# A change to a kernel

A Trainium2 kernel in Tile. Each change is traced through the code before it is run; then its result is given, and at the end why.

## The inputs

From the reference program:

~~~python
D_MODEL = 1024
BATCH = 1
SEQ = 2048
DEPTH = 1
CHUNK = 64
Q_BLOCK = 128
N_MIXERS = 2
EPS = 1e-6
NEG_INF = -1e30
N_MEM = 256
MEM_HEADS = 4
MEM_HEAD_DIM = 64
MEM_WIDTH = MEM_HEADS * MEM_HEAD_DIM
POOL_WINDOWS = (2, 4, 8, 16)
POOL_GROUPS = len(POOL_WINDOWS)
POOL_GROUP_DIM = 192
POOL_WIDTH = POOL_GROUPS * POOL_GROUP_DIM
MLA_HEADS = 6
QK_NOPE = 128
QK_ROPE = 64
V_HEAD = 128
Q_LORA = 384
KV_LORA = 256
MLA_WIDTH = MLA_HEADS * V_HEAD
ROPE_THETA = 10000.0
MIX_WIDTH = POOL_WIDTH + MEM_WIDTH
POOL_IN = POOL_WIDTH + MEM_WIDTH + MIX_WIDTH
MLA_IN = Q_LORA + KV_LORA + QK_ROPE + MEM_WIDTH + MIX_WIDTH
N_POOL_LAYERS = (DEPTH + N_MIXERS - 1) // N_MIXERS
N_MLA_LAYERS = DEPTH // N_MIXERS
kernel_name = "hybrid_pool_mla_memory_trunk"
_drawn_inputs = setup_inputs
def setup_inputs(seed: int = 0) -> dict:
    key = jax.random.key(seed)
    ks = jax.random.split(key, 20)
    f32 = jnp.float32
    def nrm(k, shape, fan_in):
        return jax.random.normal(k, shape, f32) * (fan_in ** -0.5)
    def gain(k, shape):
        return 1.0 + 0.02 * jax.random.normal(k, shape, f32)
    x = jax.random.normal(ks[0], (BATCH, SEQ, D_MODEL), f32)
    mem = jax.random.normal(ks[1], (BATCH, N_MEM, D_MODEL), f32)
    start = jax.random.randint(ks[2], (BATCH, 1), 0, 4096, dtype=jnp.int32)
    positions = (start + jnp.arange(SEQ, dtype=jnp.int32)[None, :]).astype(jnp.int32)
    return {
        "x": x,
        "mem": mem,
        "positions": positions,
        "norm_g": gain(ks[3], (DEPTH, D_MODEL)),
        "mem_norm_g": gain(ks[4], (D_MODEL,)),
        "w_mem_kv": nrm(ks[5], (DEPTH, D_MODEL, 2 * MEM_WIDTH), D_MODEL),
        "w_out": nrm(ks[6], (DEPTH, MIX_WIDTH, D_MODEL), MIX_WIDTH),
        "pool_w_in": nrm(ks[7], (N_POOL_LAYERS, D_MODEL, POOL_IN), D_MODEL),
        "pool_w_group": nrm(ks[8], (N_POOL_LAYERS, POOL_GROUPS, POOL_GROUP_DIM, POOL_GROUP_DIM), POOL_GROUP_DIM),
        "pool_scale": gain(ks[9], (N_POOL_LAYERS, POOL_WIDTH)),
        "mla_w_in": nrm(ks[10], (N_MLA_LAYERS, D_MODEL, MLA_IN), D_MODEL),
        "mla_q_norm_g": gain(ks[11], (N_MLA_LAYERS, Q_LORA)),
        "mla_w_uq": nrm(ks[12], (N_MLA_LAYERS, Q_LORA, MLA_HEADS * (QK_NOPE + QK_ROPE)), Q_LORA),
        "mla_kv_norm_g": gain(ks[13], (N_MLA_LAYERS, KV_LORA)),
        "mla_w_ukv": nrm(ks[14], (N_MLA_LAYERS, KV_LORA, MLA_HEADS * (QK_NOPE + V_HEAD)), KV_LORA),
        "final_norm_g": gain(ks[15], (D_MODEL,)),
    }
def setup_inputs(seed=0):
    import zlib
    import numpy as np
    out = dict(_drawn_inputs(seed))
    spreads = {}
    factors = {'norm_g': 5.063, 'mem_norm_g': 27.433, 'pool_scale': 21.235, 'final_norm_g': 8.17}
    for name, (base, spread) in spreads.items():
        noise = np.random.default_rng([zlib.crc32(name.encode()), seed]).standard_normal(out[name].shape)
        drawn = base * np.exp(spread * noise) if base else spread * noise
        out[name] = __import__('jax').numpy.asarray(drawn.astype(out[name].dtype))
    for name, factor in factors.items():
        out[name] = (out[name] * factor).astype(out[name].dtype)
    return out
~~~

## The kernel

This version passes the check below.

~~~python
from contextlib import ExitStack
import concourse.bass as bass
import concourse.tile as tile
from concourse import mybir
from concourse.masks import make_identity
from concourse._compat import with_exitstack
F32 = mybir.dt.float32
F32R = mybir.dt.float32r
BF16 = mybir.dt.bfloat16
AF = mybir.ActivationFunctionType
ALU = mybir.AluOpType
AX = mybir.AxisListType
P = 128
D = 1024
S = 2048
KT = D // P
BT = 512
NB = S // BT
QT = BT // P
NMEM = 256
GD = 192
NJ = 6
WINDOWS = (2, 4, 8, 16)
HALO = 16
EPS = 1e-6
def _split(nc, hi, lo, src, hi_eng):
    if hi_eng == "pool":
        nc.gpsimd.tensor_scalar(hi, src, 1.0, 1.0, ALU.mult, ALU.mult)
    elif hi_eng == "act":
        nc.scalar.copy(hi, src)
    else:
        nc.vector.tensor_copy(hi, src)
    nc.vector.tensor_tensor(out=lo, in0=src, in1=hi.bitcast(F32), op=ALU.subtract)
def _mm3(nc, ps, ahi, alo, bhi, blo, start, stop):
    nc.tensor.matmul(ps, lhsT=ahi, rhs=bhi, start=start, stop=False)
    nc.tensor.matmul(ps, lhsT=ahi, rhs=blo, start=False, stop=False)
    nc.tensor.matmul(ps, lhsT=alo, rhs=bhi, start=False, stop=stop)
@with_exitstack
def trunk(ctx, tc, x, xT, mem, memT, norm_g, mem_norm_g, w_mem, w_out, w_in, w_uT, w_g, p_scale, final_g,
          cinv, out):
    nc = tc.nc
    pool = lambda name, bufs, **kw: ctx.enter_context(tc.tile_pool(name=name, bufs=bufs, **kw))
    const = pool("const", 1)
    raw = pool("raw", 4)
    whl = pool("whl", 3)
    big = pool("big", 1)
    hp = pool("hp", 8)
    zp = pool("zp", 2)
    sgp = pool("sgp", 2)
    att = pool("att", 2)
    small = pool("small", 4)
    ps_mm = pool("ps_mm", 4, space=bass.MemoryType.PSUM)
    ps_s = pool("ps_s", 2, space=bass.MemoryType.PSUM)
    ps_t = pool("ps_t", 2, space=bass.MemoryType.PSUM)
    dram = pool("dram", 1, space=bass.MemoryType.DRAM)
    wga = hp.tile([P, D], F32, name="h")[:, :4 * GD].rearrange("p (l a e) -> p l a e", l=2, a=2)
    wgb = hp.tile([P, D], F32, name="h")[:, :2 * GD].rearrange("p (a e) -> p a e", a=2)
    psc = hp.tile([P, D], F32, name="h")[:, :4 * GD]
    wus = [big.tile([P, KT, BT], F32, name=n).rearrange("p k t -> p (k t)") for n in ("bh", "bl")]
    wus = [wus[k // 5][:, (k % 5) * 6 * P:(k % 5 + 1) * 6 * P].rearrange("p (g d) -> p g d", g=6) for k in range(KT)]
    for l in range(2):
        nc.sync.dma_start(out=wga[:, l], in_=w_g[l::2, 0:128, :].rearrange("g c e -> c g e"))
        if l == 0:
            nc.sync.dma_start(out=wus[0], in_=w_uT[0])
        nc.sync.dma_start(out=wgb[64 * l:64 * l + 64], in_=w_g[l::2, 128:192, :].rearrange("g c e -> c g e"))
    nc.sync.dma_start(out=psc, in_=p_scale.rearrange("(o f) -> o f", o=1).broadcast_to([P, 4 * GD]))
    for k in range(1, KT):
        nc.sync.dma_start(out=wus[k], in_=w_uT[k])
    w_z = dram.tile([NJ, P, KT, P], F32, name="w_z")
    for k in range(KT):
        zs = whl.tile([P, 4 * GD], F32, name="wlo")
        for l in range(2):
            ps = ps_mm.tile([P, 2, GD], F32, name="mm")
            r = slice(64 * l, 64 * l + 64)
            for a in range(2):
                nc.tensor.matmul(ps[:, a, :], lhsT=wus[k][:, 2 * a + l, :], rhs=wga[:, l, a, :], start=True, stop=False)
                nc.tensor.matmul(ps[:, a, :], lhsT=wus[k][r, 4 + a, :], rhs=wgb[r, a, :], start=False, stop=True)
            by_pair = lambda t: t.rearrange("p (a l e) -> p l a e", a=2, l=2)[:, l]
            nc.vector.tensor_tensor(out=by_pair(zs), in0=ps, in1=by_pair(psc), op=ALU.mult)
        nc.scalar.dma_start(out=w_z[:, :, k, :].rearrange("j p f -> p j f"), in_=zs.rearrange("p (j f) -> p j f", f=P))
    ident = const.tile([P, P], F32, name="ident")
    make_identity(nc, ident)
    gx = const.tile([P, KT], F32, name="gx")
    nc.scalar.dma_start(out=gx, in_=norm_g)
    half = const.tile([P, QT], F32, name="half")
    nc.vector.memset(half, -0.5)
    halo = const.tile([P, NJ, HALO], F32, name="halo")
    nc.vector.memset(halo, 0.0)
    def rstd_of(ssq, n):
        v = small.tile([P, QT], F32, name="var")
        nc.vector.tensor_scalar(v[:, :n], ssq, 1.0 / D, EPS, ALU.mult, ALU.add)
        r = small.tile([P, QT], F32, name="rstd")
        nc.gpsimd.tensor_tensor(out=r[:, :n], in0=v[:, :n], in1=half[:, :n], op=ALU.pow)
        return r
    def sum_sq(src, acc):
        n = src.shape[-1]
        junk = (small.tile([P, BT], BF16, name="junk", bufs=1) if n == BT else
                zp.tile([P, D], BF16, name="rbc", bufs=1))
        nc.scalar.activation(out=junk, in_=src, func=AF.Square, accum_out=acc)
    def bcast_cols(r, n, dst):
        ps = ps_t.tile([P, BT], F32, name="pt")
        for t in range(n):
            rb = small.tile([P, P], F32, name="rb", bufs=2)
            nc.vector.tensor_copy(rb, r[:, t:t + 1].broadcast_to([P, P]))
            nc.tensor.matmul(ps[:, t * P:(t + 1) * P], lhsT=rb, rhs=ident, start=True, stop=True)
        nc.vector.tensor_copy(dst, ps[:, :n * P])
    khi = const.tile([P, 2, 2, NMEM], F32R, name="khi")
    klo = const.tile([P, 2, 2, NMEM], F32R, name="klo")
    vhi = const.tile([P, 2, 2, GD], F32R, name="vhi")
    vlo = const.tile([P, 2, 2, GD], F32R, name="vlo")
    def memory():
        gm = const.tile([P, KT], F32, name="gm")
        nc.scalar.dma_start(out=gm, in_=mem_norm_g)
        ssm = small.tile([P, 2], F32, name="ssm", bufs=1)
        for t in range(2):
            mt = raw.tile([P, D], F32, name="raw")
            nc.sync.dma_start(out=mt, in_=mem[t * P:(t + 1) * P, :])
            sum_sq(mt, ssm[:, t:t + 1])
        rm = rstd_of(ssm, 2)
        rmb = att.tile([P, NMEM], F32, name="pr", bufs=3)
        bcast_cols(rm, 2, rmb)
        nc.vector.tensor_scalar_mul(rmb, rmb, 0.125)
        mts = []
        for c in range(2):
            mt = raw.tile([P, 4, NMEM], F32, name="raw")
            nc.sync.dma_start(out=mt, in_=memT[c])
            nc.vector.tensor_tensor(out=mt, in0=mt, in1=gm[:, 4 * c:4 * c + 4].unsqueeze(2).broadcast_to([P, 4, NMEM]),
                                    op=ALU.mult)
            mts.append(mt)
        pk = [ps_mm.tile([P, NMEM], F32, name="mm") for _ in range(4)]
        for c in range(4):
            wm = raw.tile([P, 2, BT], F32, name="raw")
            nc.sync.dma_start(out=wm, in_=w_mem[c])
            for kk in range(2):
                k = 2 * c + kk
                mk = mts[k // 4][:, k % 4, :]
                for p in range(2):
                    nc.tensor.matmul(pk[p], lhsT=wm[:, kk, p * P:(p + 1) * P], rhs=mk, start=k == 0, stop=k == KT - 1)
                for t in range(2):
                    nc.tensor.matmul(pk[2 + t], lhsT=mk[:, t * P:(t + 1) * P], rhs=wm[:, kk, NMEM:], start=k == 0,
                                     stop=k == KT - 1)
        for p in range(2):
            kf = att.tile([P, NMEM], F32, name="pr", bufs=3)
            nc.vector.tensor_tensor(out=kf, in0=pk[p], in1=rmb, op=ALU.mult)
            for h in range(2):
                r, o = slice(64 * h, 64 * h + 64), slice(64 - 64 * h, 128 - 64 * h)
                _split(nc, khi[r, p, h, :], klo[r, p, h, :], kf[r], "act")
                nc.scalar.dma_start(out=khi[o, p, h, :].bitcast(F32), in_=khi[r, p, h, :].bitcast(F32))
                nc.scalar.dma_start(out=klo[o, p, h, :].bitcast(F32), in_=klo[r, p, h, :].bitcast(F32))
        for v in (vhi, vlo):
            nc.vector.memset(v[:, :, :, 64:128].bitcast(F32), 0.0)
        for t in range(2):
            vf = att.tile([P, NMEM], F32, name="pr", bufs=3)
            nc.vector.tensor_scalar_mul(vf, pk[2 + t], rm[:, t:t + 1])
            src = vf.rearrange("p (a h d) -> p a h d", a=2, h=2)
            for h in range(2):
                o = slice(h * P, h * P + 64)
                _split(nc, vhi[:, t, :, o], vlo[:, t, :, o], src[:, :, h, :], "act")
    def load_w(src, shape):
        wr = raw.tile(shape, F32, name="raw")
        nc.sync.dma_start(out=wr, in_=src)
        hi = whl.tile(shape, F32R, name="whi")
        lo = whl.tile(shape, F32R, name="wlo")
        _split(nc, hi, lo, wr, "pool")
        return hi, lo
    def load_rows(b, t, ss):
        h = hp.tile([P, D], F32, name="h")
        nc.sync.dma_start(out=h, in_=x[b * BT + t * P:b * BT + (t + 1) * P, :])
        sum_sq(h, ss[:, t:t + 1])
        return h
    def row_scale(ss):
        rb = zp.tile([P, BT], F32, name="rbc", bufs=1)
        bcast_cols(rstd_of(ss, QT), QT, rb)
        return rb
    def prep_block(b, rb):
        xh = big.tile([P, KT, BT], F32R, name="xh")
        xl = big.tile([P, KT, BT], F32R, name="xl")
        for c in range(4):
            xr = raw.tile([P, 2, BT], F32, name="raw")
            nc.sync.dma_start(out=xr, in_=xT[b, :, 2 * c:2 * c + 2, :])
            for kk in range(2):
                k = 2 * c + kk
                xk = xr[:, kk, :]
                if b == 0 and kk == 1:
                    nc.gpsimd.tensor_scalar(xk, xk, gx[:, k:k + 1], 1.0, ALU.mult, ALU.mult)
                    nc.gpsimd.tensor_tensor(out=xk, in0=xk, in1=rb, op=ALU.mult)
                else:
                    nc.vector.scalar_tensor_tensor(out=xk, in0=xk, scalar=gx[:, k:k + 1], in1=rb, op0=ALU.mult,
                                                   op1=ALU.mult)
                _split(nc, xh[:, k, :], xl[:, k, :], xr[:, kk, :], "act")
        return xh, xl
    def block(b, hs, xh, xl):
        bh = big.tile([P, KT, BT], F32R, name="bh")
        bl = big.tile([P, KT, BT], F32R, name="bl")
        def project(src):
            hi, lo = load_w(src, [P, KT, P])
            ps = ps_mm.tile([P, BT], F32, name="mm")
            for k in range(KT):
                _mm3(nc, ps, hi[:, k, :], lo[:, k, :], xh[:, k, :], xl[:, k, :], k == 0, k == KT - 1)
            return ps
        def to_branch(prod, e, cols=slice(0, BT)):
            _split(nc, bh[:, e, cols], bl[:, e, cols], prod, "act")
        mq = att.tile([P, 2, 2, BT], F32R, name="mq", bufs=1)
        sg = {}
        y = {}
        probs = {}
        pts = {}
        def mem_query(p):
            ps = project(w_in[p])
            qh = att.tile([P, BT], F32R, name="qh", bufs=1)
            ql = att.tile([P, BT], F32R, name="ql", bufs=1)
            _split(nc, qh, ql, ps, "act")
            for h in range(2):
                r, o = slice(64 * h, 64 * h + 64), slice(64 - 64 * h, 128 - 64 * h)
                nc.scalar.dma_start(out=mq[r, p, h, :].bitcast(F32), in_=qh[r].bitcast(F32))
                nc.scalar.dma_start(out=mq[o, p, h, :].bitcast(F32), in_=ql[r].bitcast(F32))
        def gate(j):
            ps = project(w_in[2 + j])
            sg[j] = sgp.tile([P, BT], F32, name="sg" if j < NJ else "sgm")
            nc.scalar.activation(out=sg[j], in_=ps, func=AF.Silu)
        def pooled(j):
            ps = project(w_z[j])
            z = zp.tile([P, HALO + BT], F32, name="z")
            N = HALO + BT
            nc.scalar.copy(z[:, :HALO], halo[:, j, :])
            nc.scalar.copy(z[:, HALO:], ps)
            if b + 1 < NB:
                nc.scalar.copy(halo[:, j, :], z[:, BT:])
            g0, g1 = (P * j) // GD, (P * j + 64) // GD
            prev, off, sums = z, 0, {}
            for g in range(g1 + 1):
                step = 1 << g
                cur = zp.tile([P, N], F32, name="win", bufs=4)
                rows = slice(0, P) if g <= g0 else slice(64, P)
                a = off + step
                nc.gpsimd.tensor_tensor(out=cur[rows, a:], in0=prev[rows, a:], in1=prev[rows, off:N - step],
                                        op=ALU.add)
                prev, off = cur, a
                sums[g] = cur
            y[j] = z, sums
        def pooled_out(j):
            z, sums = y.pop(j)
            g0, g1 = (P * j) // GD, (P * j + 64) // GD
            yt = sums[g1][:, HALO:]
            for g, rr in ([(g0, slice(0, P))] if g0 == g1 else [(g0, slice(0, 64)), (g1, slice(64, P))]):
                if b == 0:
                    e = small.tile([P, HALO], F32, name="edge")
                    nc.vector.tensor_tensor(out=e[rr], in0=sums[g][rr, HALO:2 * HALO], in1=ci[rr, j, :], op=ALU.mult)
                nc.vector.scalar_tensor_tensor(out=yt[rr], in0=sums[g][rr, HALO:], scalar=1.0 / WINDOWS[g],
                                               in1=z[rr, HALO:], op0=ALU.mult, op1=ALU.subtract)
                if b == 0:
                    nc.vector.tensor_tensor(out=yt[rr, :HALO], in0=e[rr], in1=z[rr, HALO:2 * HALO], op=ALU.subtract)
            nc.vector.tensor_tensor(out=yt, in0=yt, in1=sg[j], op=ALU.mult)
            to_branch(yt, j)
        def scores(i):
            p, t = divmod(i, QT)
            ps = ps_s.tile([P, 2, NMEM], F32, name="sc")
            for h in range(2):
                c = slice(t * P, (t + 1) * P)
                nc.tensor.matmul(ps[:, h, :], lhsT=mq[:, p, h, c], rhs=khi[:, p, h, :], start=True, stop=False)
                nc.tensor.matmul(ps[:, h, :], lhsT=mq[:, p, h, c], rhs=klo[:, p, h, :], start=False, stop=True)
            nm = small.tile([P, 2], F32, name="nm")
            nc.vector.tensor_reduce(out=nm, in_=ps, axis=AX.X, op=ALU.max, negate=True)
            pr = att.tile([P, 2, NMEM], F32, name="pr", bufs=3)
            su = small.tile([P, 2], F32, name="su")
            for h in range(2):
                nc.scalar.activation(out=pr[:, h, :], in_=ps[:, h, :], func=AF.Exp, bias=nm[:, h:h + 1],
                                     accum_out=su[:, h:h + 1])
            rc = small.tile([P, 2], F32, name="rc")
            nc.vector.reciprocal(rc, su)
            for h in range(2):
                nc.vector.tensor_scalar_mul(pr[:, h, :], pr[:, h, :], rc[:, h:h + 1])
            probs[i] = pr
        def transposes(i):
            u, v = divmod(i, 2)
            if v == 0:
                pts[u] = (att.tile([P, 4, NMEM], F32R, name="pth", bufs=1), att.tile([P, 4, NMEM], F32R, name="ptl", bufs=1))
            pr = probs.pop(i)
            ps = ps_t.tile([P, 4, P], F32, name="pt")
            for h in range(2):
                for kt in range(2):
                    nc.tensor.transpose(ps[:, 2 * h + kt, :], pr[:, h, kt * P:(kt + 1) * P], ident)
            c = slice(v * P, (v + 1) * P)
            _split(nc, pts[u][0][:, :, c], pts[u][1][:, :, c], ps, "act")
        def mix_values(u):
            p, hf = divmod(u, 2)
            th, tl = pts.pop(u)
            ps = ps_mm.tile([P, NMEM], F32, name="mm")
            for h in range(2):
                for kt in range(2):
                    w = slice(64 * h, 64 * h + P)
                    n = 2 * h + kt
                    _mm3(nc, ps, vhi[:, kt, p, w], vlo[:, kt, p, w], th[:, n, :], tl[:, n, :], n == 0, n == 3)
            c = slice(hf * NMEM, (hf + 1) * NMEM)
            pm = sg[NJ + p][:, c]
            nc.vector.tensor_tensor(out=pm, in0=ps, in1=pm, op=ALU.mult)
            to_branch(pm, NJ + p, c)
        order = [("q", 0), ("q", 1), ("g", 6), ("g", 7)]
        for j in range(NJ - 1, -1, -1):
            order += [("z", j), ("g", j)]
        for s, (kind, j) in enumerate(order):
            if s == 2 and b == 0:
                memory()
            {"q": mem_query, "g": gate, "z": pooled}[kind](j)
            if s >= 6 and kind == "z":
                pooled_out(j + 1)
            if 0 <= s - 4 < 8:
                transposes(s - 4)
            if s >= 6 and s % 2 == 0 and s < 14:
                mix_values((s - 6) // 2)
            if 0 <= s - 2 < 8:
                scores(s - 2)
            if b + 1 < NB and s >= 11:
                if s == 11:
                    ss = small.tile([P, QT], F32, name="ss")
                    nxt = []
                if s < 15:
                    nxt.append(load_rows(b + 1, s - 11, ss))
                else:
                    rb = row_scale(ss)
        pooled_out(0)
        sso = small.tile([P, 2, QT], F32, name="sso", bufs=2)
        for dh in range(2):
            cols = slice(dh * BT, (dh + 1) * BT)
            pss = [ps_mm.tile([P, BT], F32, name="mm") for _ in range(QT)]
            for group in ((3,), (2,), (1, 0)):
                ws = {c: load_w(w_out[c, dh], [P, 2, BT]) for c in group}
                for t in range(QT):
                    tk = slice(t * P, (t + 1) * P)
                    for c in group:
                        for kk in (1, 0):
                            k = 2 * c + kk
                            _mm3(nc, pss[t], bh[:, k, tk], bl[:, k, tk], ws[c][0][:, kk, :], ws[c][1][:, kk, :],
                                 k == 7, k == 0)
            if dh == 0 and b + 1 < NB:
                nxt = nxt, *prep_block(b + 1, rb)
            for t in range(QT):
                nc.vector.tensor_tensor(out=hs[t][:, cols], in0=pss[t], in1=hs[t][:, cols], op=ALU.add)
                sum_sq(hs[t][:, cols], sso[:, dh, t:t + 1])
        for t in range(QT):
            st = small.tile([P, 1], F32, name="st")
            nc.vector.tensor_tensor(out=st, in0=sso[:, 0, t:t + 1], in1=sso[:, 1, t:t + 1], op=ALU.add)
            ro = rstd_of(st, 1)
            nc.vector.scalar_tensor_tensor(out=hs[t], in0=hs[t], scalar=ro[:, 0:1], in1=gf, op0=ALU.mult,
                                           op1=ALU.mult)
            nc.scalar.dma_start(out=out[b * BT + t * P:b * BT + (t + 1) * P, :], in_=hs[t])
        return nxt if b + 1 < NB else None
    ss0 = small.tile([P, QT], F32, name="ss")
    h0 = [load_rows(0, t, ss0) for t in range(QT)]
    prep = h0, *prep_block(0, row_scale(ss0))
    ci = const.tile([P, NJ, HALO], F32, name="ci")
    nc.scalar.dma_start(out=ci, in_=cinv)
    gf = const.tile([P, D], F32, name="gf")
    nc.scalar.dma_start(out=gf, in_=final_g.rearrange("(o d) -> o d", o=1).broadcast_to([P, D]))
    for b in range(NB):
        prep = block(b, *prep)
def kernel(**inputs):
    import numpy as np
    import concourse.bacc as bacc
    from concourse.bass_utils import run_bass_kernel_spmd as run
    a = {k: np.asarray(v) for k, v in inputs.items()}
    c = np.ascontiguousarray
    x = c(a["x"][0])
    w_in = a["pool_w_in"][0]
    pw = NJ * P
    def tiles(w):
        return w.reshape(KT, P, -1, P).transpose(2, 1, 0, 3)
    ut = w_in[:, :pw].T.reshape(4, GD, KT, P)
    ua = ut[:, :P].transpose(2, 1, 0, 3)
    ub = ut[:, P:].reshape(2, 2 * 64, KT, P).transpose(2, 1, 0, 3)
    rows = np.arange(P)[:, None] + P * np.arange(NJ)[None, :]
    win = np.asarray(WINDOWS, np.float32)[rows // GD]
    cnt = np.minimum(np.arange(1, HALO + 1, dtype=np.float32)[None, None, :], win[:, :, None])
    args = {
        "x": x,
        "xT": c(x.reshape(NB, BT, KT, P).transpose(0, 3, 2, 1)),
        "mem": c(a["mem"][0]),
        "memT": c(a["mem"][0].reshape(NMEM, 2, 4, P).transpose(1, 3, 2, 0)),
        "norm_g": c(a["norm_g"][0].reshape(KT, P).T),
        "mem_norm_g": c(a["mem_norm_g"].reshape(KT, P).T),
        "w_mem": c(a["w_mem_kv"][0].reshape(4, 2, P, 2 * NMEM).transpose(0, 2, 1, 3)),
        "w_out": c(a["w_out"][0].reshape(4, 2, P, 2, BT).transpose(0, 3, 2, 1, 4)),
        "w_in": c(tiles(w_in[:, pw:])),
        "w_uT": c(np.concatenate([ua, ub], axis=2)),
        "w_g": c(a["pool_w_group"][0]),
        "p_scale": c(a["pool_scale"][0]),
        "final_g": c(a["final_norm_g"]),
        "cinv": (1.0 / cnt).astype(np.float32),
    }
    nc = bacc.Bacc("TRN2", target_bir_lowering=False, num_devices=1)
    aps = {k: nc.dram_tensor(f"in_{k}", v.shape, mybir.dt.from_np(v.dtype), kind="ExternalInput").ap()
           for k, v in args.items()}
    aps["out"] = nc.dram_tensor("out_y", (S, D), F32, kind="ExternalOutput").ap()
    with tile.TileContext(nc) as tc:
        trunk(tc, **aps)
    r = run(nc, [{f"in_{k}": v for k, v in args.items()}], core_ids=[0])
    return r.results[0]["out_y"].reshape(1, S, D)
~~~

## The check

Each version is built for the chip and then run in the instruction-level simulator with its race detector on. The run must end, and the outputs must be finite and agree with the reference within bounds. A version can fail by a data race, a semaphore race, a deadlock, NaN or inf, wrong values, a read of memory that it has not written, or a refusal by the build. The simulator fills memory that was never written with NaN and refuses most reads of bytes that still belong to an earlier tile. Tile gives a tile its slot at its first write; tiles of one tag take their slots in the order in which the code first writes them, while other ready work may be reordered; a deadlock over slots is found when the kernel is built. The race detector takes semaphore waits and drains, with what follows from them, as order. Queue order serves between TensorE's matmuls and transposes, except in the row-tile case below; on another engine it does not order a compute instruction's write after an earlier compute instruction's read, whatever the distance. It also counts as data races, when nothing orders them, two engines on one PSUM bank and 32-partition quadrant, reads included; two matmuls from different row tiles of one tiling mode into one bank and quadrant; and two Pool instructions in which different Q7 cores both read or both write the same 16 partitions, the cores being counted from each operand's start partition. A wait on an engine's compute instruction covers its earlier compute instructions. Most reads of SBUF or PSUM bytes last written under another tensor's name are refused, padding included.

## Change 1, to the kernel above

~~~diff
--- before.py
+++ after.py
@@ -53,9 +53,9 @@
     ps_s = pool("ps_s", 2, space=bass.MemoryType.PSUM)
     ps_t = pool("ps_t", 2, space=bass.MemoryType.PSUM)
     dram = pool("dram", 1, space=bass.MemoryType.DRAM)
-    wga = hp.tile([P, D], F32, name="h")[:, :4 * GD].rearrange("p (l a e) -> p l a e", l=2, a=2)
-    wgb = hp.tile([P, D], F32, name="h")[:, :2 * GD].rearrange("p (a e) -> p a e", a=2)
-    psc = hp.tile([P, D], F32, name="h")[:, :4 * GD]
+    wga = whl.tile([P, D], F32, name="wlo")[:, :4 * GD].rearrange("p (l a e) -> p l a e", l=2, a=2)
+    wgb = whl.tile([P, D], F32, name="wlo")[:, :2 * GD].rearrange("p (a e) -> p a e", a=2)
+    psc = whl.tile([P, D], F32, name="wlo")[:, :4 * GD]
     wus = [big.tile([P, KT, BT], F32, name=n).rearrange("p k t -> p (k t)") for n in ("bh", "bl")]
     wus = [wus[k // 5][:, (k % 5) * 6 * P:(k % 5 + 1) * 6 * P].rearrange("p (g d) -> p g d", g=6) for k in range(KT)]
     for l in range(2):
@@ -68,7 +68,7 @@
         nc.sync.dma_start(out=wus[k], in_=w_uT[k])
     w_z = dram.tile([NJ, P, KT, P], F32, name="w_z")
     for k in range(KT):
-        zs = whl.tile([P, 4 * GD], F32, name="wlo")
+        zs = wus[k].rearrange("p g d -> p (g d)")
         for l in range(2):
             ps = ps_mm.tile([P, 2, GD], F32, name="mm")
             r = slice(64 * l, 64 * l + 64)
@@ -77,7 +77,7 @@
                 nc.tensor.matmul(ps[:, a, :], lhsT=wus[k][r, 4 + a, :], rhs=wgb[r, a, :], start=False, stop=True)
             by_pair = lambda t: t.rearrange("p (a l e) -> p l a e", a=2, l=2)[:, l]
             nc.vector.tensor_tensor(out=by_pair(zs), in0=ps, in1=by_pair(psc), op=ALU.mult)
-        nc.scalar.dma_start(out=w_z[:, :, k, :].rearrange("j p f -> p j f"), in_=zs.rearrange("p (j f) -> p j f", f=P))
+        nc.scalar.dma_start(out=w_z[:, :, k, :].rearrange("j p f -> p j f"), in_=wus[k])
     ident = const.tile([P, P], F32, name="ident")
     make_identity(nc, ident)
     gx = const.tile([P, KT], F32, name="gx")
@@ -98,7 +98,7 @@
                 zp.tile([P, D], BF16, name="rbc", bufs=1))
         nc.scalar.activation(out=junk, in_=src, func=AF.Square, accum_out=acc)
     def bcast_cols(r, n, dst):
-        ps = ps_t.tile([P, BT], F32, name="pt")
+        ps = ps_mm.tile([P, BT], F32, name="mm")
         for t in range(n):
             rb = small.tile([P, P], F32, name="rb", bufs=2)
             nc.vector.tensor_copy(rb, r[:, t:t + 1].broadcast_to([P, P]))
@@ -112,6 +112,29 @@
         gm = const.tile([P, KT], F32, name="gm")
         nc.scalar.dma_start(out=gm, in_=mem_norm_g)
         ssm = small.tile([P, 2], F32, name="ssm", bufs=1)
+        mhl = []
+        for c in range(2):
+            mt = raw.tile([P, 4, NMEM], F32, name="raw")
+            nc.sync.dma_start(out=mt, in_=memT[c])
+            mh, ml = (hp.tile([P, 4, NMEM], F32R, name="h") for _ in range(2))
+            for kk in range(4):
+                g = gm[:, 4 * c + kk:4 * c + kk + 1]
+                nc.scalar.mul(mh[:, kk, :], mt[:, kk, :], g)
+                nc.vector.scalar_tensor_tensor(out=ml[:, kk, :], in0=mt[:, kk, :], scalar=g,
+                                               in1=mh[:, kk, :].bitcast(F32), op0=ALU.mult, op1=ALU.subtract)
+            mhl.append((mh, ml))
+        pk = [pl.tile([P, NMEM], F32, name=n) for pl, n in ((ps_s, "sc"), (ps_t, "pt")) for _ in range(2)]
+        for c in range(4):
+            hi, lo = load_w(w_mem[c], [P, 2, BT])
+            for kk in range(2):
+                k = 2 * c + kk
+                mh, ml = (m[:, k % 4, :] for m in mhl[k // 4])
+                for p in range(2):
+                    w = slice(p * P, (p + 1) * P)
+                    _mm3(nc, pk[p], hi[:, kk, w], lo[:, kk, w], mh, ml, k == 0, k == KT - 1)
+                for t in range(2):
+                    w = slice(t * P, (t + 1) * P)
+                    _mm3(nc, pk[2 + t], mh[:, w], ml[:, w], hi[:, kk, NMEM:], lo[:, kk, NMEM:], k == 0, k == KT - 1)
         for t in range(2):
             mt = raw.tile([P, D], F32, name="raw")
             nc.sync.dma_start(out=mt, in_=mem[t * P:(t + 1) * P, :])
@@ -120,25 +143,6 @@
         rmb = att.tile([P, NMEM], F32, name="pr", bufs=3)
         bcast_cols(rm, 2, rmb)
         nc.vector.tensor_scalar_mul(rmb, rmb, 0.125)
-        mts = []
-        for c in range(2):
-            mt = raw.tile([P, 4, NMEM], F32, name="raw")
-            nc.sync.dma_start(out=mt, in_=memT[c])
-            nc.vector.tensor_tensor(out=mt, in0=mt, in1=gm[:, 4 * c:4 * c + 4].unsqueeze(2).broadcast_to([P, 4, NMEM]),
-                                    op=ALU.mult)
-            mts.append(mt)
-        pk = [ps_mm.tile([P, NMEM], F32, name="mm") for _ in range(4)]
-        for c in range(4):
-            wm = raw.tile([P, 2, BT], F32, name="raw")
-            nc.sync.dma_start(out=wm, in_=w_mem[c])
-            for kk in range(2):
-                k = 2 * c + kk
-                mk = mts[k // 4][:, k % 4, :]
-                for p in range(2):
-                    nc.tensor.matmul(pk[p], lhsT=wm[:, kk, p * P:(p + 1) * P], rhs=mk, start=k == 0, stop=k == KT - 1)
-                for t in range(2):
-                    nc.tensor.matmul(pk[2 + t], lhsT=mk[:, t * P:(t + 1) * P], rhs=wm[:, kk, NMEM:], start=k == 0,
-                                     stop=k == KT - 1)
         for p in range(2):
             kf = att.tile([P, NMEM], F32, name="pr", bufs=3)
             nc.vector.tensor_tensor(out=kf, in0=pk[p], in1=rmb, op=ALU.mult)
@@ -176,24 +180,31 @@
         xh = big.tile([P, KT, BT], F32R, name="xh")
         xl = big.tile([P, KT, BT], F32R, name="xl")
         for c in range(4):
-            xr = raw.tile([P, 2, BT], F32, name="raw")
+            xr = (raw if b else hp).tile([P, 2, BT], F32, name="raw" if b else "h")
             nc.sync.dma_start(out=xr, in_=xT[b, :, 2 * c:2 * c + 2, :])
             for kk in range(2):
                 k = 2 * c + kk
-                xk = xr[:, kk, :]
-                if b == 0 and kk == 1:
-                    nc.gpsimd.tensor_scalar(xk, xk, gx[:, k:k + 1], 1.0, ALU.mult, ALU.mult)
-                    nc.gpsimd.tensor_tensor(out=xk, in0=xk, in1=rb, op=ALU.mult)
+                xk, hi, lo, g = xr[:, kk, :], xh[:, k, :], xl[:, k, :], gx[:, k:k + 1]
+                if rb is None:
+                    nc.scalar.mul(hi, xk, g)
+                    nc.vector.scalar_tensor_tensor(out=lo, in0=xk, scalar=g, in1=hi.bitcast(F32), op0=ALU.mult,
+                                                   op1=ALU.subtract)
                 else:
-                    nc.vector.scalar_tensor_tensor(out=xk, in0=xk, scalar=gx[:, k:k + 1], in1=rb, op0=ALU.mult,
-                                                   op1=ALU.mult)
-                _split(nc, xh[:, k, :], xl[:, k, :], xr[:, kk, :], "act")
+                    nc.vector.scalar_tensor_tensor(out=xk, in0=xk, scalar=g, in1=rb, op0=ALU.mult, op1=ALU.mult)
+                    _split(nc, hi, lo, xk, "act")
         return xh, xl
     def block(b, hs, xh, xl):
+        first = [load_w(w_in[p], [P, KT, P]) for p in range(2)]
+        if hs is None:
+            ss = small.tile([P, QT], F32, name="ss")
+            hs = [load_rows(b, t, ss) for t in range(QT)]
+            scale = row_scale(ss)
+        else:
+            scale = None
         bh = big.tile([P, KT, BT], F32R, name="bh")
         bl = big.tile([P, KT, BT], F32R, name="bl")
         def project(src):
-            hi, lo = load_w(src, [P, KT, P])
+            hi, lo = first.pop(0) if first else load_w(src, [P, KT, P])
             ps = ps_mm.tile([P, BT], F32, name="mm")
             for k in range(KT):
                 _mm3(nc, ps, hi[:, k, :], lo[:, k, :], xh[:, k, :], xl[:, k, :], k == 0, k == KT - 1)
@@ -209,6 +220,10 @@
             ps = project(w_in[p])
             qh = att.tile([P, BT], F32R, name="qh", bufs=1)
             ql = att.tile([P, BT], F32R, name="ql", bufs=1)
+            if scale is not None:
+                qf = zp.tile([P, HALO + BT], F32, name="win", bufs=4)[:, :BT]
+                nc.vector.tensor_tensor(out=qf, in0=ps, in1=scale, op=ALU.mult)
+                ps = qf
             _split(nc, qh, ql, ps, "act")
             for h in range(2):
                 r, o = slice(64 * h, 64 * h + 64), slice(64 - 64 * h, 128 - 64 * h)
@@ -217,13 +232,19 @@
         def gate(j):
             ps = project(w_in[2 + j])
             sg[j] = sgp.tile([P, BT], F32, name="sg" if j < NJ else "sgm")
+            if scale is not None:
+                nc.vector.tensor_tensor(out=sg[j], in0=ps, in1=scale, op=ALU.mult)
+                ps = sg[j]
             nc.scalar.activation(out=sg[j], in_=ps, func=AF.Silu)
         def pooled(j):
             ps = project(w_z[j])
             z = zp.tile([P, HALO + BT], F32, name="z")
             N = HALO + BT
             nc.scalar.copy(z[:, :HALO], halo[:, j, :])
-            nc.scalar.copy(z[:, HALO:], ps)
+            if scale is not None:
+                nc.vector.tensor_tensor(out=z[:, HALO:], in0=ps, in1=scale, op=ALU.mult)
+            else:
+                nc.scalar.copy(z[:, HALO:], ps)
             if b + 1 < NB:
                 nc.scalar.copy(halo[:, j, :], z[:, BT:])
             g0, g1 = (P * j) // GD, (P * j + 64) // GD
@@ -299,17 +320,20 @@
         for j in range(NJ - 1, -1, -1):
             order += [("z", j), ("g", j)]
         for s, (kind, j) in enumerate(order):
-            if s == 2 and b == 0:
-                memory()
+            d = s
+            if b == 0:
+                d -= 2
+                if s == 4:
+                    memory()
             {"q": mem_query, "g": gate, "z": pooled}[kind](j)
             if s >= 6 and kind == "z":
                 pooled_out(j + 1)
-            if 0 <= s - 4 < 8:
-                transposes(s - 4)
-            if s >= 6 and s % 2 == 0 and s < 14:
-                mix_values((s - 6) // 2)
-            if 0 <= s - 2 < 8:
-                scores(s - 2)
+            if 0 <= d - 4 < 8:
+                transposes(d - 4)
+            if d >= 6 and d % 2 == 0 and d < 14:
+                mix_values((d - 6) // 2)
+            if 0 <= d - 2 < 8:
+                scores(d - 2)
             if b + 1 < NB and s >= 11:
                 if s == 11:
                     ss = small.tile([P, QT], F32, name="ss")
@@ -337,17 +361,18 @@
             for t in range(QT):
                 nc.vector.tensor_tensor(out=hs[t][:, cols], in0=pss[t], in1=hs[t][:, cols], op=ALU.add)
                 sum_sq(hs[t][:, cols], sso[:, dh, t:t + 1])
-        for t in range(QT):
-            st = small.tile([P, 1], F32, name="st")
-            nc.vector.tensor_tensor(out=st, in0=sso[:, 0, t:t + 1], in1=sso[:, 1, t:t + 1], op=ALU.add)
-            ro = rstd_of(st, 1)
-            nc.vector.scalar_tensor_tensor(out=hs[t], in0=hs[t], scalar=ro[:, 0:1], in1=gf, op0=ALU.mult,
-                                           op1=ALU.mult)
-            nc.scalar.dma_start(out=out[b * BT + t * P:b * BT + (t + 1) * P, :], in_=hs[t])
+                if dh == 0:
+                    nc.vector.tensor_scalar(sso[:, 0, t:t + 1], sso[:, 0, t:t + 1], 1.0 / D, EPS, ALU.mult, ALU.add)
+                    continue
+                var, ro = (small.tile([P, 1], F32, name=n) for n in ("varo", "rstdo"))
+                nc.vector.tensor_scalar(var, sso[:, 1, t:t + 1], 1.0 / D, sso[:, 0, t:t + 1], ALU.mult, ALU.add)
+                nc.gpsimd.tensor_tensor(out=ro, in0=var, in1=half[:, :1], op=ALU.pow)
+                for c in ((slice(0, BT), slice(BT, D)) if b == NB - 1 and t == QT - 1 else (slice(0, D),)):
+                    nc.vector.scalar_tensor_tensor(out=hs[t][:, c], in0=hs[t][:, c], scalar=ro, in1=gf[:, c],
+                                                   op0=ALU.mult, op1=ALU.mult)
+                    nc.scalar.dma_start(out=out[b * BT + t * P:b * BT + (t + 1) * P, c], in_=hs[t][:, c])
         return nxt if b + 1 < NB else None
-    ss0 = small.tile([P, QT], F32, name="ss")
-    h0 = [load_rows(0, t, ss0) for t in range(QT)]
-    prep = h0, *prep_block(0, row_scale(ss0))
+    prep = None, *prep_block(0, None)
     ci = const.tile([P, NJ, HALO], F32, name="ci")
     nc.scalar.dma_start(out=ci, in_=cinv)
     gf = const.tile([P, D], F32, name="gf")
~~~

### Trace

1. The diff, hunk by hunk.
 - Preamble: `wga`, `wgb`, `psc` move from `hp`/"h" to `whl`/"wlo" (3 slots). `zs` becomes a view of `wus[k]`, and the store to `w_z` reads `wus[k]`.
 - `bcast_cols`: PSUM tile moves from `ps_t`/"pt" to `ps_mm`/"mm" (4 slots).
 - `memory`: products moved ahead of the row statistics, split into `mh`/`ml` in "h"; `pk` in "sc" and "pt".
 - `prep_block`: for b = 0 `xr` in "h", no row scale applied.
 - `block`: `first` preloads two weights; for b = 0 the rows and `scale` are made inside and applied in `mem_query`, `gate`, `pooled`.
 - Order loop: `memory()` moves to s = 4, and memory attention is delayed by two in block 0.
 - Output tail: per-t statistics from `sso`, new tags "varo" and "rstdo", the last store in two halves.

2. Slots of the preamble. "wlo" has 3 slots, taken by `wga`, `wgb`, `psc`. `zs` no longer uses the tag. The next "wlo" tile is the `lo` of the first `load_w`, after all the preamble's reads. `wga` uses 768 of 1024 columns, as before. Every column read has been written by its DMA: `wgb` rows 0-63 at l = 0 and 64-127 at l = 1. Slots close.

3. In-place `zs`. Question: does the first `l` overwrite weights that the second still needs? `wus[k]` is 6 blocks of 128 columns, 768 in all.
 - l = 0 matmuls read blocks 0 and 2, and rows 0-63 of blocks 4 and 5.
 - The vector instruction sits inside `for l in range(2)`: `out=by_pair(zs)` with "p (a l e)", a = 2, l = 2, e = 192. At l = 0 it writes columns 0-191 and 384-575 on all 128 partitions.
 - l = 1 then reads `wus[k][:, 2 * a + l, :]`: block 1 (128-255) and block 3 (384-511), plus rows 64-127 of block 4 (512-639) and block 5.
 Columns 128-191, 384-511 and 512-575 already hold products. Tile orders the l = 1 matmuls after that write, as program order asks, so there is no race, but they take products for weights. This happens for every k from 0 to 7. `w_z` is wrong for the l = 1 groups: finite, wrong pooled values. A wrong-values fault stands if the run is reached.

4. Store to `w_z`: `in_=wus[k]` is [128, 6, 128], matching "p j f". It reads after both vector writes. Closes on shape.

5. `prep_block(0, None)`: four `xr` take "h" slots 0-3, [P, 2, 512] fp32, 4 KiB like the others. `nc.scalar.mul(hi, xk, g)` takes a [128, 1] scale, which ScalarE accepts as a pointer operand; the DVE subtract takes `g` as its pointer scalar. `gx` is loaded earlier. Closes.

6. Start of `block(0)`: `first` holds two "whi"/"wlo" pairs of three. `load_rows` takes four more "h" slots, eight in all. `sum_sq(h, ...)` has n = 1024, so its junk is `zp.tile([P, D], BF16, name="rbc", bufs=1)`; each is released after its own ACTIVATE. `row_scale(ss)` then makes `rb = zp.tile([P, BT], F32, name="rbc", bufs=1)`, takes the only "rbc" slot and returns it as `scale`. So far this goes through.

7. Lifetime of `scale`. Its readers in block 0 are the `nc.vector.tensor_tensor(... in1=scale ...)` in `mem_query` (s = 0, 1), `gate` (s = 2, 3, then odd s to 15) and `pooled` (s = 4, 6, ... 14). The last is `gate(0)` at s = 15. A tile's release depends on all its accessors, so the slot is held to s = 15.

8. Question: does anything between s = 0 and s = 15 need "rbc"? `memory()` at s = 4 comes before `pooled(5)`. It runs `sum_sq(mt, ssm[:, t:t + 1])` with `mt` [P, D], n = 1024, not BT. The junk is therefore an "rbc" tile with one slot. Its first write must wait for the release of `scale`, that is for the reads at s = 4 to 15.

9. Question: can those reads run ahead of `memory()`, so that the wait merely delays it? Following `memory()`: junk ACTIVATE → `ssm` → `rstd_of(ssm, 2)` → `bcast_cols(rm, 2, rmb)`, whose `ps` is now an "mm" tile, first written by a matmul on `rb` taken from `rm`. Tiles of one tag are first written in code order. The "mm" tile of `project(w_z[5])` at s = 4 comes after the "mm" tile of `bcast_cols`. So `pooled(5)` cannot write its PSUM tile, and its read of `scale` cannot run, before `bcast_cols` starts. The cycle is: junk waits for `scale`'s release; the release waits for `pooled(5)`; its "mm" tile waits for the "mm" tile in `bcast_cols`; that waits for `rm`, hence for junk.

10. A second route checks this without the bcast tile. `scores(0)` at s = 4 needs `khi`, made from `kf` = `pk` × `rmb`. `transposes(0)` follows at s = 6, and `mix_values(0)` at d = 6, s = 8 takes an "mm" tile. `gate(3)` at s = 9 takes its "mm" tile after it and reads `scale`. So the cycle also closes through data. No reordering of ready work breaks either.

11. The before version for contrast: `rb` there was read only in `prep_block`, so "rbc" was free when `memory()` ran its `sum_sq`. The long-lived `scale` is the new thing.

12. `load_rows(1, ...)` at s = 11 also wants "rbc" junk before `scale`'s last read at s = 15. Alone it need only be delayed: the reads at s = 12 to 15 do not use `nxt`. That one closes.

13. `memory` products: `mh`/`ml` take four "h" tiles, reusing the `xr` slots after their splits. `pk` fills both "sc" and both "pt" slots; `scores(0)` and `transposes(0)` come after `kf` and `vf` read them. `raw` has 4 slots for short-lived tiles. `load_w` at this point finds free "whi"/"wlo" slots, since the earlier projections finish. Closes.

14. Attention delay: with d = s − 2, scores run at s = 4-11, transposes at 6-13, `mix_values` at s = 8, 10, 12, 14. Each mix follows both transposes of its pair. Closes.

15. Tail: `sso[:, 0]` becomes the mean plus EPS at dh = 0; at dh = 1 `var` = sso1/D + that, with an immediate and a pointer scalar. Pool's `pow` reads SBUF only. Column slices cover 0-1023. Closes.

16. Weighing. Two faults are certain: the slot cycle on "rbc" and the overwritten weights. Added space is slight, and no operand was found illegal. The slot cycle is met first, since a deadlock over slots is found when the kernel is built, while the wrong `w_z` would show only in a finished run. The forecast is a deadlock at build, between `scale` and the junk of `memory()` through "mm".

Verdict before the run: it deadlocks (chance of passing: 2 in 100).

### Result

The version deadlocked.

~~~text
DeadlockException: Deadlock detected!
Tile z_925 (needed by I-926, InstTensorCopy from kernel.py::243) is waiting for a slot of tag 'z' (without tag= or offset=, a tile's tag is its name) of pool 'zp' (bufs=2); all of that tag's slots are held by z_688, z_795.
Tile rbc_603 (needed by I-604, InstActivation from kernel.py::99) is waiting for a slot of tag 'rbc' (without tag= or offset=, a tile's tag is its name) of pool 'zp' (bufs=1); all of that tag's slots are held by rbc_290.
Tile whi_840 (needed by I-842, InstTensorScalarPtr from kernel.py::28) is waiting for a slot of tag 'whi' (without tag= or offset=, a tile's tag is its name) of pool 'whl' (bufs=3); all of that tag's slots are held by whi_659, whi_717, whi_766.
Tile raw_986 (needed by I-987, InstDMACopy from kernel.py::165) is waiting for a slot of tag 'raw' (without tag= or offset=, a tile's tag is its name) of pool 'raw' (bufs=4); all of that tag's slots are held by raw_601, raw_605, raw_838, raw_894.
Tile h_2463 (needed by I-2464, InstDMACopy from kernel.py::172) is waiting for a slot of tag 'h' (without tag= or offset=, a tile's tag is its name) of pool 'hp' (bufs=8); all of that tag's slots are held by h_1185, h_1260, h_1305, h_1373, h_274, h_278, h_282, h_286.
If the tiles on a line above must be live at the same time, raise bufs= for their tag or give some of them another tag.
  line 419, in kernel: with tile.TileContext(nc) as tc:
~~~

## Trying a fix

Steps 8 and 9 found it: rbc_603 is the first junk of `memory()`, rbc_290 is `scale`; raw_601 and raw_605 are the two `mt`. Squaring `mt` in place needs no slot. The overwrite in step 3 is mended too: both products precede either write.

~~~diff
--- before.py
+++ after.py
@@ -70,12 +70,15 @@
     for k in range(KT):
         zs = wus[k].rearrange("p g d -> p (g d)")
+        pz = []
         for l in range(2):
             ps = ps_mm.tile([P, 2, GD], F32, name="mm")
+            pz.append(ps)
             r = slice(64 * l, 64 * l + 64)
             for a in range(2):
                 nc.tensor.matmul(ps[:, a, :], lhsT=wus[k][:, 2 * a + l, :], rhs=wga[:, l, a, :], start=True, stop=False)
                 nc.tensor.matmul(ps[:, a, :], lhsT=wus[k][r, 4 + a, :], rhs=wgb[r, a, :], start=False, stop=True)
+        for l in range(2):
             by_pair = lambda t: t.rearrange("p (a l e) -> p l a e", a=2, l=2)[:, l]
-            nc.vector.tensor_tensor(out=by_pair(zs), in0=ps, in1=by_pair(psc), op=ALU.mult)
+            nc.vector.tensor_tensor(out=by_pair(zs), in0=pz[l], in1=by_pair(psc), op=ALU.mult)
         nc.scalar.dma_start(out=w_z[:, :, k, :].rearrange("j p f -> p j f"), in_=wus[k])
     ident = const.tile([P, P], F32, name="ident")
@@ -139,5 +142,5 @@
             mt = raw.tile([P, D], F32, name="raw")
             nc.sync.dma_start(out=mt, in_=mem[t * P:(t + 1) * P, :])
-            sum_sq(mt, ssm[:, t:t + 1])
+            nc.scalar.activation(out=mt, in_=mt, func=AF.Square, accum_out=ssm[:, t:t + 1])
         rm = rstd_of(ssm, 2)
         rmb = att.tile([P, NMEM], F32, name="pr", bufs=3)
~~~

`memory()` no longer asks for "rbc", so `rm` and the "mm" tile of `bcast_cols` proceed. The junk of `load_rows(1, ...)` only waits for `gate(0)`. No SBUF is added; two of four "mm" slots are live per `k` in the preamble. `mt` has no later reader. The remaining risk is a fault that the deadlock hid, such as accuracy of the split memory products; passing is likely. Chance of passing: 86 in 100.

The patched version passed the check.

The run confirms that the build ends and that the values hold with both edits together; neither edit was tested alone, and the patched version was not run on a chip. The patch cures both faults. In the preamble the vector write for `l = 0` now comes only after the matmuls for `l = 1`. `load_rows(1, ...)` still takes its junk from "rbc", so its squares wait for the last read of `scale` in `gate(0)`; that is a delay and not a fault.

## Why change 1 failed

Tiles of one tag are first written in code order, by the check's stated rule, so a tile must not wait for a slot whose remaining readers need, through data or through that write order, work that itself waits for the tile. Before the change, block 0's `rb` was read only in `prep_block(0, ...)`, which needed nothing from `memory()`.

The second rule: a result written in place may overwrite bytes only after the last read that needs their old values. Before, `zs` was a separate "wlo" tile.

On a chip. The build stops while the instructions are being ordered, so no program exists and nothing reaches a chip.

The trace in hindsight. Steps 7 to 9 decided the deadlock, and step 3 found the second fault, which stayed unseen because the build stopped.

Step 10's second route through `gate(3)` also holds in the code. The message fits step 9's route as the one met first: all three "whi" slots stay held, the first likely by the weights of `pooled(5)`, which the second route alone would have let run.

Step 12 holds too: in the patched version the junk of `load_rows(1, ...)` still shares the tag with `scale`, and the build ends.

To carry over. When a change makes a tile live longer, list every later tile of its tag that needs its slot before its last read in the code, and check whether the remaining readers depend on that later tile through data or through the write order of another tag.
